# A change to a kernel

A Trainium2 kernel in Tile. Each change is traced through the code before it is run; then its result is given, and at the end why.

## The inputs

From the reference program:

~~~python
D_MODEL = 1024
BATCH = 1
SEQ = 512
DEPTH = 1
DEC_BATCH = 1
DEC_SEQ = 2048
PAST_LEN = 128
N_HEADS = 8
QK_NOPE = 64
QK_ROPE = 32
V_DIM = 64
Q_RANK = 256
KV_RANK = 128
ATTN_W = N_HEADS * V_DIM
Q_BLOCK = 128
ROPE_THETA = 10000.0
SSM_W = D_MODEL // 2
SSM_GROUP = 16
SSM_GROUPS = SSM_W // SSM_GROUP
SSM_STATE = 64
N_DIR = 2
DT_MIN = 1e-3
DT_MAX = 1e-1
IN_W = Q_RANK + KV_RANK + QK_ROPE + SSM_W
MIX_W = ATTN_W + SSM_W
D_FF = 4 * D_MODEL
EPS = 1e-6
kernel_name = "hymba_s5_mla_encoder"
_first_inputs = setup_inputs
_narrow_inputs = setup_inputs
~~~

The reference program's inputs, by name, type and shape:

~~~text
x_prompt: float32 [1, 512, 1024]
x_sample: float32 [1, 2048, 1024]
norm1_g: float32 [1, 1024]
w_in: float32 [1, 1024, 928]
q_norm_g: float32 [1, 256]
w_uq: float32 [1, 256, 768]
kv_norm_g: float32 [1, 128]
w_ukv: float32 [1, 128, 1024]
lam_re: float32 [1, 2, 32, 64]
lam_im: float32 [1, 2, 32, 64]
log_dt: float32 [1, 2, 32]
b_re: float32 [1, 2, 32, 64, 16]
b_im: float32 [1, 2, 32, 64, 16]
c_re: float32 [1, 2, 32, 16, 64]
c_im: float32 [1, 2, 32, 16, 64]
d_skip: float32 [1, 512]
w_glu: float32 [1, 512, 512]
b_glu: float32 [1, 512]
attn_out_g: float32 [1, 512]
ssm_out_g: float32 [1, 512]
w_out: float32 [1, 1024, 1024]
norm2_g: float32 [1, 1024]
w_mlp1: float32 [1, 1024, 4096]
w_mlp2: float32 [1, 4096, 1024]
final_g: float32 [1024]
~~~

## The kernel

This version passes the check below. Parts that the changes do not touch are left out, as marked.

~~~python
from contextlib import ExitStack
import numpy as np
import concourse.bass as bass
import concourse.tile as tile
from concourse import mybir
F32 = mybir.dt.float32
F32R = mybir.dt.float32r
AF = mybir.ActivationFunctionType
ALU = mybir.AluOpType
AX = mybir.AxisListType
PSUM = bass.MemoryType.PSUM
D = 1024
TP, TS = 512, 2048
T = TP + TS
NB = T // 512
# ... lines 16 to 18 left out
SCALE = 1.0 / float(np.sqrt(96.0))
NJ = 322
FF = 4096
NG = 2
# ... lines 23 to 25 left out
WAIT = 14
DVE_SUM = (2, 4)
POOL_X = ()
GLU_AT = 20
GLU_LAG = 0.0
QB = 1
# ... lines 32 to 38 stand in the diff
QR = 2
E_STT = False
N2, N3 = 10, 6
K_AT = 2
S0, S1 = 5, 30
S0F = 9
# ... lines 45 to 63 left out
WAIT2 = 10
NW, NW2 = 4, 4
LP = 100
N2A = 2
QKV = [("k", 0), ("q", 4), ("v", 0), ("q", 5), ("k", 1), ("v", 1), ("q", 0), ("k", 2), ("v", 2), ("q", 1),
       ("k", 3), ("v", 3), ("q", 2), ("q", 3)]
# ... lines 70 to 76 stand in the diff
SPY = 1
MANUAL = (ENG.PE, ENG.Activation, ENG.DVE, ENG.Pool, ENG.SP)
def order(n):
    return np.arange(n).reshape(n // 8, 8).T.reshape(-1)
def result(gen):
    while True:
# ... lines 83 to 86 left out
def paced(state):
    while state:
# ... lines 89 to 96 left out
class Later:
# ... lines 98 to 101 left out
    def add(self, n, f):
        while len(self.due) < n:
            self.due.append([])
        self.due[n - 1].append(f)
    def step(self):
        for f in self.due.pop(0) if self.due else ():
            f()
class Weights:
    DMA, HI, LO = 6, 4, 3
    def __init__(self, build, pool, raw_pool, srcs):
        self.build, self.pool, self.raw_pool, self.srcs = build, pool, raw_pool, srcs
        self.raw, self.tiles = {}, {}
        self.n = [0, 0, 0]
        self.clock = self.used = 0
    def load(self, upto):
        while self.n[0] < min(upto, len(self.srcs)):
            raw = self.raw_pool.tile([128, 4, 128], F32, tag="wr", name="wr")
            self.build.dma(raw, self.srcs[self.n[0]][0])
            self.raw[self.n[0]] = raw
            self.n[0] += 1
    def cast(self, upto):
        while self.n[1] < min(upto, len(self.srcs)):
            i = self.n[1]
            self.load(i + 1)
            wh = self.pool.tile([128, 4, 128], F32R, tag="wh", name="wh")
            wl = self.pool.tile([128, 4, 128], F32R, tag="wl", name="wl")
            self.build.hi(wh, self.raw[i])
            self.tiles[i] = (wh, wl)
            self.n[1] += 1
    def rest(self, upto):
        while self.n[2] < min(upto, len(self.srcs)):
            i = self.n[2]
            self.cast(i + 1)
            wh, wl = self.tiles[i]
            self.build.lo(wl, self.raw.pop(i), wh, self.srcs[i][1])
            self.n[2] += 1
    def tick(self):
        c = self.clock
        if c % 1 == 0:
            self.rest(int(c) + self.LO)
# ... lines 142 to 145 left out
    def take(self):
        self.rest(self.used + 1)
        self.used += 1
        return self.tiles.pop(self.used - 1)
class Build:
# ... lines 151 to 153 left out
    def dma(self, out, in_):
        self.nc.sync.dma_start(out=out, in_=in_)
    def hi(self, out, in_, **kw):
        self.nc.scalar.activation(out, in_, AF.Copy, **kw)
    def lo(self, out, in_, hi, eng=None):
        (eng or self.nc.vector).tensor_tensor(out, in_, hi.bitcast(F32), ALU.subtract)
    def mm3(self, ps, wh, wl, xh, xl, start=True, stop=True):
        mm = self.nc.tensor.matmul
        mm(ps, wh, xh, start=start, stop=False)
        mm(ps, wh, xl, start=False, stop=False)
        mm(ps, wl, xh, start=False, stop=stop)
    def pool(self, es, side, name, bufs, psum=False):
        kw = {"space": PSUM} if psum else {}
        return es.enter_context(self.tc.tile_pool(name=name, bufs=bufs, side=side, **kw))
    def constants(self, pool):
# ... lines 169 to 178 left out
        self.g1, self.g2, self.gf = gn[:, 0:8], gn[:, 8:16], gn[:, 16:24]
        nc.vector.tensor_scalar(gn[:, 28:32], gn[:, 28:32], 0.5, None, ALU.mult)
        self.gm, self.gq, self.gkv = gn[:, 24:32], gn[:, 32:34], gn[:, 34:35]
    def columns(self, sq, dim, ps_pool, sp, ptag, keep=None, by=None):
# ... lines 183 to 187 left out
        c = sp.tile([128, n], F32, tag="stcol", name="stcol") if keep is None else keep
# ... lines 189 to 206 left out
    def rstd(self, sq, dim, ps_pool, sp, ptag, keep=None, by=None):
        c = yield from self.columns(sq, dim, ps_pool, sp, ptag, keep, by)
        for _ in range(RS):
            yield
        return self.spread(c, ps_pool, ptag)
    def load_w(self, pool, raw_pool, name, nk, cols, step, gains=None, between=None):
        wh = pool.tile([128, nk, cols], F32R, name=name + "h")
        wl = pool.tile([128, nk, cols], F32R, name=name + "l")
        for k in range(0, nk, step):
            raw = raw_pool.tile([128, step, cols], F32, tag="wraw", name="wraw")
            self.dma(raw, self.i[name][:, k:k + step])
            if between is not None:
                between(k)
            if gains is None:
                self.hi(wh[:, k:k + step], raw)
                self.lo(wl[:, k:k + step], raw, wh[:, k:k + step])
                continue
            for j in range(step):
                g = gains[:, k + j:k + j + 1]
                self.hi(wh[:, k + j], raw[:, j], scale=g)
                self.nc.vector.scalar_tensor_tensor(wl[:, k + j], raw[:, j], g, wh[:, k + j].bitcast(F32),
                                                    ALU.mult, ALU.subtract)
        return wh, wl
    def ssum(self, x, n, sp, tag):
        nc = self.nc
        w = x.shape[-1]
        sq = sp.tile([128, n, w], F32, tag=tag, name=tag)
# ... lines 234 to 236 left out
        while m > 1:
# ... lines 238 to 240 left out
    def project_u(self, es):
        nc = self.nc
        S = "right"
        wp = self.pool(es, S, "uw", 1)
        rp = self.pool(es, S, "ur", UR)
        xr = self.pool(es, S, "ux", 2)
        xp = self.pool(es, S, "uh", UH)
        op = self.pool(es, S, "uo", 3)
        sp = self.pool(es, S, "us", 1)
        pm = self.pool(es, S, "up", 6, True)
        pst = self.pool(es, S, "uq", 1, True)
        xh, xl = [], []
        def split_x(k):
            h_ = xp.tile([128, 512], F32R, tag="xh", name="xh")
            l_ = xp.tile([128, 512], F32R, tag="xl", name="xl")
            self.hi(h_, x[:, k])
            self.lo(l_, x[:, k], h_)
            xh.append(h_)
            xl.append(l_)
# ... lines 260 to 263 left out
        wh, wl = self.load_w(wp, rp, "w_u", 8, 512, 1, self.g1, first_x)
        yield 0.0
        for b in range(NB):
            if b:
                x = xr.tile([128, 8, 512], F32, tag="x", name="x")
                xh, xl = [], []
# ... lines 270 to 273 left out
            acc = sp.tile([128, 512], F32, tag="acc", name="acc", bufs=2)
            add = nc.vector if b in DVE_SUM else nc.gpsimd
            for k in range(8):
                sq = acc if k == 0 else sp.tile([128, 512], F32, tag="sq", name="sq", bufs=4)
# ... lines 278 to 280 left out
            r = result(self.rstd(acc, D, pst, sp, "stat", self.rsc[:, b]))
            rs = sp.tile([128, 512], F32, tag="rs", name="rs", bufs=2)
            nc.scalar.activation(rs, r, AF.Copy)
            self.dma(self.rs1[b:b + 1], rs[0:1])
            for ms in ((0, 1), (2, 3)):
                todo = [(m, pm.tile([128, 512], F32, tag="mm", name="mm")) for m in ms]
                for k in range(8):
                    for m, ps in todo:
                        c = slice(128 * m, 128 * m + 128)
                        self.mm3(ps, wh[:, k, c], wl[:, k, c], xh[k], xl[k], k == 0, k == 7)
# ... lines 291 to 302 left out
    def project_qkv(self, es):
        nc = self.nc
        S = "right"
        wp = self.pool(es, S, "qw", 1)
        sp = self.pool(es, S, "qs", 1)
        op = self.pool(es, S, "qo", QO)
        pm = self.pool(es, S, "qp", 3, True)
        rp = self.pool(es, S, "qr", QR)
# ... lines 311 to 321 stand in the diff
                    for k in range(0, 8, 2):
                        x = xr.tile([128, 2, 256], F32, tag="x", name="x")
                        self.dma(x, self.i["xT"][:, k:k + 2, 256 * n:256 * n + 256])
                        xs[n] += [x[:, 0], x[:, 1]]
            def latents(b):
# ... lines 327 to 361 stand in the diff
                                self.hi(d, ps)
                            else:
                                nc.vector.tensor_tensor(d, ps, rs[0:mm, t0:t0 + 256], ALU.mult)
                        later.add(2, out)
                while later:
                    later.step()
                    yield 0.4
            load_x(0)
# ... lines 370 to 382 stand in the diff
        def step(cost):
            later.step()
            return cost
        tok = slice(b * 512, (b + 1) * 512)
        cq_t = sp.tile([128, 512], F32, tag="cos", name="cos")
        sn_t = sp.tile([128, 512], F32, tag="sin", name="sin")
        sk_t = sp.tile([64, 512], F32, tag="sik", name="sik")
        self.dma(cq_t, self.i["cosT"][:, tok])
        self.dma(sn_t, self.i["sinT"][:, tok])
        self.dma(sk_t[32:64], self.i["sinK"][:, tok])
        tmp = lambda n: sp.tile([128, 512], F32, tag=f"r{n}", name=f"r{n}")
        sq = [tmp(n) for n in range(3)]
        for k in (2, 0, 1):
# ... lines 396 to 402 stand in the diff
                try:
                    next(r)
                except StopIteration as e:
                    r = e.value
# ... lines 407 to 423 stand in the diff
            via = turn[0] % PT == 0
            t = {}
            def first():
                t["o"] = o = op.tile(shape, F32R, tag="qk", name="qk")
                t["hl"] = h_, l_ = parts(o)
                t["x"] = ps
                if via:
                    t["x"] = op.tile([128, 512], F32, tag="ev", name="ev")
                    S.activation(t["x"], ps, AF.Copy)
                self.hi(h_, view(t["x"]))
            def second():
                self.lo(t["hl"][1], view(t["x"]), t["hl"][0], GP if via else V)
            later.add(EV, first)
            later.add(EV + 1, second)
            later.add(EV + 3, lambda: store(t["o"].bitcast(F32)))
        def put_rows(ps, store):
            put(ps, [128, 2, 512], lambda o: (o[:, 0], o[:, 1]), lambda x: x, store)
        kr = c[3]
        t1, t2 = tmp(0)[0:32], tmp(1)[0:32]
        ko = op.tile([32, 2, 512], F32R, tag="ro", name="kro", bufs=1)
        V.tensor_tensor(t1, kr[0:32], cq_t[0:32], ALU.mult)
        V.tensor_tensor(t2, kr[32:64], sk_t[32:64], ALU.mult)
        V.tensor_tensor(t1, t1, t2, ALU.add)
        later.add(1, lambda: self.hi(ko[:, 0], t1))
        later.add(2, lambda: self.lo(ko[:, 1], t1, ko[:, 0]))
        later.add(4, lambda: self.dma(self.Kr[b], ko.bitcast(F32)))
        yield step(1.2)
        rp_ = []
# ... lines 452 to 468 stand in the diff
                    c_, s_ = tmp(2 * m - 8), tmp(2 * m - 7)
                    later.add(EV, lambda c_=c_, ps=ps: V.tensor_tensor(c_, ps, cq_t, ALU.mult))
                    later.add(EV, lambda s_=s_, ps=ps: V.tensor_tensor(s_, ps, sn_t, ALU.mult))
                    rp_.append((c_, s_))
                    if m == 5:
                        (c1, s1), (c2, s2) = rp_
                        later.add(EV + 1, lambda: GP.tensor_tensor(c1, c1, s2, ALU.subtract))
                        later.add(EV + 1, lambda: GP.tensor_tensor(c2, c2, s1, ALU.add))
                        def rope(r_, x):
                            o = op.tile([128, 2, 512], F32R, tag="ro", name="qr", bufs=1)
                            self.hi(o[:, 0], x)
                            later.add(2, lambda: self.lo(o[:, 1], x, o[:, 0], GP))
# ... lines 481 to 483 left out
            yield step(1.1)
            yield step(1.1)
        while later:
            yield step(0.8)
# ... lines 488 to 496 left out
    def ssm_prep(self, kp, tp):
        nc = self.nc
        V, S = nc.vector, nc.scalar
        def t32(name, pool=tp, n=32):
            return pool.tile([128, n], F32, name=name)
# ... lines 502 to 509 stand in the diff
        V.tensor_tensor(zi, lim, dt, ALU.mult)
        S.activation(er, zr, AF.Exp)
        q, r = t32("q"), t32("r")
        V.tensor_scalar(q, zi, float(1 / (2 * np.pi)), 12582912.0, ALU.mult, ALU.add)
        V.tensor_scalar(q, q, 12582912.0, None, ALU.subtract)
        c1 = 6.28125
        c2 = float(np.float32(np.round((2 * np.pi - c1) * 2 ** 21) / 2 ** 21))
        c3 = float(np.float32(2 * np.pi - c1 - c2))
# ... lines 518 to 521 left out
        sn, cs = t32("sn"), t32("cs")
        S.activation(sn, r, AF.Sin)
        S.activation(cs, r, AF.Sin, scale=0.5)
# ... lines 525 to 533 left out
        while w < 8:
            bc = lambda c: P[:, c, :, w:w + 1].to_broadcast([128, 32, w])
            sl = slice(1, w + 1)
            dl = slice(w + 1, 2 * w + 1)
# ... lines 538 to 540 left out
        e8 = tp.tile([128, 2, 32], F32, name="e8")
        ca, sa = cs, sn
        for s in range(3):
            t1 = t32("sqa")
            dst_c, dst_s = (e8[:, 0], e8[:, 1]) if s == 2 else (t32(f"c{s}"), t32(f"s{s}"))
# ... lines 546 to 561 left out
        bc = lambda c: e8[:, c].unsqueeze(2).to_broadcast([128, 32, 8])
# ... lines 563 to 565 left out
        den, am = t32("den"), t32("am")
# ... lines 567 to 585 left out
        for d in range(2):
            ds = slice(64 * d, 64 * d + 64)
            V.tensor_copy(self.Cz[ds, 0, :, d], C[ds, 0])
            V.tensor_scalar(self.Cz[ds, 1, :, d], C[ds, 1], -1.0, None, ALU.mult)
        self.Dc = kp.tile([128, 32], F32, name="Dc")
        self.dma(self.Dc, self.i["Dm"])
        self.mask = kp.tile([128, NJ], F32, name="mask")
        self.dma(self.mask, self.i["mask"])
        self.Es = kp.tile([128, 2, 32, ES], F32, name="Es")
# ... lines 595 to 602 stand in the diff
        while w < 512:
            if w < ES:
                bc = lambda c: st_[:, c].unsqueeze(2).to_broadcast([128, 32, w])
                self.cmul(E[:, 0, :, w:2 * w], E[:, 1, :, w:2 * w], E[:, 0, :, 0:w], E[:, 1, :, 0:w],
                          bc(0), bc(1), (te[:, 0, :, 0:w], te[:, 1, :, 0:w]), (V, nc.gpsimd))
            else:
                n = EW.index(w)
                V.tensor_copy(self.Ek[:, n, 0:2], st_)
                V.tensor_scalar(self.Ek[:, n, 2], st_[:, 1], -1.0, None, ALU.mult)
            t1, nx = t32("sqe"), tp.tile([128, 2, 32], F32, tag="nx", name="nx")
            V.tensor_tensor(t1, st_[:, 1], st_[:, 1], ALU.mult)
            V.tensor_tensor(nx[:, 0], st_[:, 0], st_[:, 0], ALU.mult)
            V.tensor_tensor(nx[:, 0], nx[:, 0], t1, ALU.subtract)
            V.scalar_tensor_tensor(nx[:, 1], st_[:, 0], 2.0, st_[:, 1], ALU.mult, ALU.mult)
            V.tensor_copy(st_, nx)
            w *= 2
            yield
    def ssm(self, es):
        tc, nc = self.tc, self.nc
        V, S, GP, PE = nc.vector, nc.scalar, nc.gpsimd, nc.tensor
        L = "left"
        bp = self.pool(es, L, "sb", 1)
        wp = self.pool(es, L, "sw", 2)
        gp = self.pool(es, L, "sg", 2)
        ps_y = self.pool(es, L, "spy", 1, True)
        Ub = [bp.tile([128, NJ], F32, name=f"U{n}") for n in range(2)]
        for u in Ub:
            V.memset(u[:, 64:65], 0.0)
            V.memset(u[:, 321:322], 0.0)
        def prep(gb):
            gs = slice(NG * gb, NG * gb + NG)
            shp = [128, NG, 8, 16]
            bh = lambda x: x.unsqueeze(3).to_broadcast(shp)
            bt = lambda x: x.unsqueeze(2).to_broadcast(shp)
            flat = lambda x: x.rearrange("p c g t h -> p c g (t h)")
            t = {}
            def products(key, pool, tab, mat, sub, add):
                ar, ai = bh(tab[:, 0, gs]), bh(tab[:, 1, gs])
                br, bi = bt(mat[0]), bt(mat[1])
                def first():
                    t[key] = pool.tile([128, 2, NG, 8, 16], F32, tag=key, name=key)
                    t["tm"] = bp.tile([128, 2, NG, 8, 16], F32, tag="tm", name="tm")
# ... lines 645 to 651 left out
            def skip():
                t["dd"] = bp.tile([128, NG, 16], F32, tag="dd", name="dd")
                V.tensor_tensor(t["dd"], self.ident[:, 0:16].unsqueeze(1).to_broadcast([128, NG, 16]),
                                self.Dc[:, gs].unsqueeze(2).to_broadcast([128, NG, 16]), ALU.mult)
                C = t["C"]
                GP.tensor_tensor(C, self.Cz[:, :, gs, 0], self.Cz[:, :, gs, 1], ALU.add)
            def kernel_rows():
                Mf = flat(t["M"])
                t["kw"] = kw = ps_y.tile([128, NG, 2, 16], F32, tag="y", name="kw")
                for g in range(NG):
                    gg = NG * gb + g
                    z = kw[0:16, g, 1]
                    PE.matmul(kw[:, g], Mf[:, 0, g], self.Cz[:, 0, gg], start=True, stop=False)
                    for c in range(2):
                        PE.matmul(z, Mf[:, c, g, 112:128], self.Cz[:, c, gg, 0], start=False, stop=False)
                    PE.matmul(z, self.ident[:, 0:16], t["dd"][:, g], start=False, stop=False)
                    PE.matmul(kw[:, g], Mf[:, 1, g], self.Cz[:, 1, gg], start=False, stop=True)
            def rows_out():
                t["ws"] = bp.tile([128, NG, 2, 16], F32, tag="ws", name="ws")
                V.tensor_copy(t["ws"], t["kw"])
            W = self.Wd[gb]
            def store():
                for g in range(NG):
# ... lines 675 to 677 left out
            def spread():
                t["T"] = wp.tile([128, NG, 128], F32, tag="T", name="T")
                for g in range(NG):
                    src = bass.AP(tensor=W.tensor, offset=W.offset + g * 3840, ap=[[16, 8], [240, 16], [1, 128]])
                    self.dma(t["T"][:, g], src)
            def turn():
                t["tr"] = ps_y.tile([128, 2, NG, 128], F32, tag="y", name="tr")
                for c in range(2):
                    for g in range(NG):
                        PE.transpose(t["tr"][:, c, g], flat(t["M"])[:, c, g], self.ident)
            def turned():
                t["Mt"] = wp.tile([128, 2, NG, 128], F32, tag="Mt", name="Mt")
                self.hi(t["Mt"], t["tr"])
            t["C"] = C = bp.tile([128, 2, NG, 16], F32, tag=f"C{gb % 2}", name="C")
            m = products("M", bp, self.pin, (self.bb[:, 0, gs], self.bb[:, 1, gs]), ALU.subtract, ALU.add)
            o = products("O", wp, self.pout, (C[:, 0], C[:, 1]), ALU.subtract, ALU.add)
            stages = [(-5 + n, f) for n, f in enumerate(m)] + [(1.5, skip)]
            stages += [(4, kernel_rows), (6, rows_out), (8, store), (12, spread), (14, turn), (16, turned)]
            stages += [(2.5 + 1.2 * n, f) for n, f in enumerate(o)]
            return t, sorted(stages, key=lambda s: s[0])
        def group(gg, t):
            g = gg % NG
            m_, g8 = gg // 8, gg % 8
            U = Ub[gg % 2]
            s = {}
            def load():
                src = self.uT[m_][16 * g8:16 * g8 + 16].rearrange("h t j -> t h j")
                self.dma(U[:, 0:64], src[:, :, 0:64])
                self.dma(U[:, 65:321], src[:, :, 64:320])
            def start():
                s["E"] = gp.tile([128, 3, NJ], F32, tag="E", name="E")
                S.activation(s["E"][:, 0:2, 0:ES], self.Es[:, :, gg], AF.Copy)
            def scaled(n):
                w = EW[n]
                k = min(w, NJ - w)
                E = s["E"]
                er, ei, en = (self.Ek[:, n, c, gg:gg + 1] for c in range(3))
                s["te"] = te = bp.tile([128, 2, 2, 128], F32, tag="te", name="te")
                S.activation(te[:, 1, 0, 0:k], E[:, 1, 0:k], AF.Copy, scale=en)
                S.activation(te[:, 1, 1, 0:k], E[:, 0, 0:k], AF.Copy, scale=ei)
                S.activation(te[:, 0, :, 0:k], E[:, 0:2, 0:k], AF.Copy, scale=er)
            def doubled(n):
                w = EW[n]
                k = min(w, NJ - w)
                GP.tensor_tensor(s["E"][:, 0:2, w:w + k], s["te"][:, 0, :, 0:k], s["te"][:, 1, :, 0:k], ALU.add)
            def rest():
                S.activation(s["E"][:, 2], s["E"][:, 1], AF.Copy, scale=-1.0)
            def decay():
                s["dec"] = gp.tile([128, NJ], F32, tag="dec", name="dec")
                S.activation(s["dec"], self.mask, AF.Copy, scale=self.r8[:, gg:gg + 1])
# ... lines 728 to 734 stand in the diff
                Sv, E, r, x = s["S"][:, :, 0:NJ], s["E"], s["r"], s["x"]
# ... lines 736 to 755 stand in the diff
                V.tensor_tensor(x, Yv, E[:, 0:1].to_broadcast([128, 2, NJ]), ALU.mult)
                V.tensor_tensor(Yv, Yv, E[:, 1:3], ALU.mult)
                V.tensor_tensor(x[:, ::-1], Yv, x[:, ::-1], ALU.add)
            def outer():
                O, x = flat(t["O"]), s["x"]
# ... lines 761 to 767 stand in the diff
            def store():
                self.dma(self.gT[m_][16 * g8:16 * g8 + 16].rearrange("h t j -> t h j"), s["ge"])
            flat = lambda x: x.rearrange("p c g t h -> p c g (t h)")
            stages = [(-8, load), (-10, start)]
# ... lines 772 to 779 stand in the diff
        for _, f in first:
            f()
        yield "u0"
        ps_s = self.pool(es, L, "sps", 1, True)
        events = []
        for gb in range(1, G // NG):
            mats[gb], stages = prep(gb)
            events += [(20 * gb - 10 + s, 1, gb, f) for s, f in stages]
        for gg in range(G):
            events += [(10 * gg + 10 + s, 0, gg, f) for s, f in group(gg, mats[gg // NG])]
        now = 0.0
        for s, _, _, f in sorted(events, key=lambda e: e[0]):
            while now + SLOT <= s:
# ... lines 793 to 795 left out
    def load_glu(self, k):
        self.dma(self.w_raw, self.i["w_glu"][:, k])
        self.hi(self.w_glu[0][:, k], self.w_raw)
        self.lo(self.w_glu[1][:, k], self.w_raw, self.w_glu[0][:, k])
    def glu(self, es, wp):
        nc = self.nc
        V, S, GP = nc.vector, nc.scalar, nc.gpsimd
        L = "left"
        gp = self.pool(es, L, "gg", 2)
        op = self.pool(es, L, "go", 1)
        pm = self.pool(es, L, "gps", 2, True)
        pn = self.pool(es, L, "gpn", 1, True)
        wh, wl = self.w_glu
        bg = wp.tile([128, 4], F32, name="bg")
# ... lines 810 to 820 left out
        def split(b, k):
# ... lines 822 to 824 left out
            self.hi(gh[b][:, k], g[b][:, k])
            self.lo(gl[b][:, k], g[b][:, k], gh[b][:, k])
        def keep(b, m, t):
            o = op.tile([128, 2, 512], F32R, tag="o", name="o", bufs=2)
            g_ = self.gm[:, 4 + m:5 + m]
            self.hi(o[:, 0], t, scale=g_)
            V.scalar_tensor_tensor(o[:, 1], t, g_, o[:, 0].bitcast(F32), ALU.mult, ALU.subtract)
            self.dma(self.sT[b][:, :, m], o.bitcast(F32))
            if m == 0:
                acc[b] = op.tile([128, 512], F32, tag="acc", name="acc", bufs=2)
                S.activation(acc[b], t, AF.Square, scale=0.5)
                return
            sq = op.tile([128, 512], F32, tag="sq", name="sq", bufs=2)
            S.activation(sq, t, AF.Square, scale=0.5)
# ... lines 839 to 843 left out
        for k in range(4):
            split(0, k)
        for b in range(NB):
            for m in range(4):
                c = slice(128 * m, 128 * m + 128)
                ps = pm.tile([128, 512], F32, tag="mm", name="mm")
                for k in range(4):
                    self.mm3(ps, wh[:, k, c], wl[:, k, c], gh[b][:, k], gl[b][:, k], k == 0, k == 3)
                t = op.tile([128, 512], F32, tag="th", name="th", bufs=3)
                S.activation(t, ps, AF.Tanh, scale=0.5, bias=bg[:, m:m + 1])
                V.scalar_tensor_tensor(t, t, 1.0, g[b][:, m], ALU.add, ALU.mult)
                if b + 1 < NB:
                    split(b + 1, m)
# ... lines 857 to 863 left out
            if b + 2 < NB:
                load(b + 2)
        if SB == NB:
            result(self.columns(acc[NB - 1], 512, pn, op, "n", self.rss[:, NB - 1]))
    def attention(self, es):
        tc, nc = self.tc, self.nc
        V, S, GP, PE = nc.vector, nc.scalar, nc.gpsimd, nc.tensor
        R = "right"
        cp = self.pool(es, R, "tc", 1)
# ... lines 873 to 877 left out
        Vt = [cp.tile([128, 16, 3, 64], F32R, name=f"V{n}") for n in range(2)]
        Kt = [cp.tile([97, 4, 2, 512], F32R, name=f"K{n}") for n in range(2)]
        onesel = cp.tile([128, 2, 128], F32, name="onesel")
# ... lines 881 to 887 left out
        def load_q(job, pool=qp):
            q = pool.tile([97, 2, 2, 512], F32R, tag="q", name="q")
            (h, b, _, n), (h2, b2, _, _) = job
            for part, rows in ((self.Qn, slice(0, 64)), (self.Qr, slice(64, 96))):
                src = part[b:b2 + 1, h] if n > 1 else part[b, h:h2 + 1:2]
# ... lines 893 to 906 left out
        def maxpass(job, q):
            mx = ep.tile([128, 8, 4], F32, tag="mx", name="mx", bufs=2)
            nc_ = job[0][3]
            for i in range(8):
                h, _, c0, _ = job[i // 4]
                for c in range(nc_):
# ... lines 913 to 918 left out
                    PE.matmul(ps, q[0:96, i // 4, 0, i % 4 * 128:i % 4 * 128 + 128],
# ... lines 920 to 922 left out
            if nc_ > 1:
                m1 = ep.tile([128, 8], F32, tag="m1", name="m1", bufs=2)
# ... lines 925 to 929 left out
            PE.transpose(ps[0:8, 0:128], m1, self.ident)
            nm = ep.tile([8, 128], F32R, tag="nm", name="nm", bufs=2)
            S.activation(nm, ps[0:8, 0:128], AF.Copy, scale=-1.0)
# ... lines 933 to 942 left out
        def tick(a=None, i=0):
            st["n"] += 1
            n = st["n"]
            if a is not None:
                k, q = Kt[a.e], a.q
                b, ks = a.c0 + i // 4, slice(i % 4 * 128, i % 4 * 128 + 128)
                ps = ps_s.tile([128, 512], F32, tag="s", name="s")
                PE.matmul(ps, k[0:96, b, 1, ks], q[0:96, 0], start=True, stop=False)
                PE.matmul(ps, k[0:96, b, 0, ks], q[0:96, 1], start=False, stop=False)
                PE.matmul(ps, k[0:97, b, 0, ks], q[0:97, 0], start=False, stop=True)
                ph = pp.tile([128, 512], F32R, tag="ph", name="ph")
                pl = pp.tile([128, 512], F32R, tag="pl", name="pl")
                S.activation(ps, ps, AF.Exp, scale=SCALE)
                self.hi(ph, ps)
# ... lines 957 to 960 left out
            for _ in range(2):
                if not ready or ready[0][0] >= n:
                    break
                _, o, j, h_, l_ = ready[0]
# ... lines 965 to 970 left out
                ready.pop(0)
                v, t = Vt[o.e], 4 * o.c0 + j
                vb = v[:, t, 0:2] if o.e else v[:, t, 1:3]
                PE.matmul(o.A, v[:, t, o.e:o.e + 2].rearrange("p a d -> p (a d)"), h_,
                          start=(j == 0), stop=(j == o.n - 1))
                PE.matmul(o.B, vb.rearrange("p a d -> p (a d)"), l_, start=(j == 0), stop=False)
# ... lines 977 to 979 left out
            while late:
                o, j, ps_, h_, l_ = late.pop(0)
# ... lines 982 to 1043 left out
        for _ in maxpass(jobs[0], qs[0]):
# ... lines 1045 to 1077 left out
        self.nc.scalar.activation(t, x, AF.Square, scale=scale)
# ... lines 1079 to 1091 left out
    def attention_half(self, b, h, l, pp):
        nc = self.nc
        V, S, GP = nc.vector, nc.scalar, nc.gpsimd
# ... lines 1095 to 1100 left out
        for _ in range(AW if b < 2 else 4):
# ... lines 1102 to 1106 left out
        for _ in range(AW2):
# ... lines 1108 to 1114 left out
        for _ in range(AW3):
            yield
        later = Later()
# ... lines 1118 to 1129 left out
    def split(self, k, x, h, l, acc, scale=1.0):
# ... lines 1131 to 1135 left out
        for _ in range(NWA if b < 2 else NW):
# ... lines 1137 to 1139 left out
        row = (self.mr if tag == "rr" else self.mt).tile([128, 512], F32, tag=tag, name="r")
# ... lines 1141 to 1148 left out
    def mlp_pre(self, b, hx, pp, wo, loaded=None, tail=()):
        V = self.nc.vector
# ... lines 1151 to 1156 left out
        half = attention()
        for _ in tail:
# ... lines 1159 to 1162 left out
        wait = WAIT if b < 2 else WAIT2
# ... lines 1164 to 1181 left out
        for k0 in (4, 0):
            for m in range(8):
                ps = pp.tile([128, 512], F32, tag="p", name="ps")
                wh, wl = wo.take()
# ... lines 1186 to 1208 left out
        for _ in range(NW2A if b < 2 else NW2):
# ... lines 1210 to 1214 left out
        later = Later()
# ... lines 1216 to 1229 left out
    def mlp(self, b, side, last_in=None):
        nc = self.nc
        V, S, GP = nc.vector, nc.scalar, nc.gpsimd
        hs, ls, xa = self.streams[b]
        later = []
        todo = None
        def step():
            nonlocal todo
            for f in later.pop(0) if later else ():
                f()
            self.ws.tick()
            if todo is None:
                todo = side()
            if todo is not None:
                next(todo, None)
        def hidden():
            ps = self.mp.tile([128, 512], F32, tag="p", name="ps")
            for k0 in (0, 4):
                wh, wl = self.ws.take()
# ... lines 1249 to 1279 left out
        for f in range(nf):
            z = yield from hidden()
            zs.append(z)
            if f % 2 == 0 and f:
                yield from project(zs[f - 2:f], None)
        while todo is not None and next(todo, todo) is not todo:
            yield 1.28
        acc = self.mt.tile([128, 512], F32, tag="acc", name="acc", bufs=1)
# ... lines 1288 to 1292 left out
        last = Later() if b == NB - 1 else None
        yield from project(zs[nf - 2:nf], acc, last)
        if last is not None:
            last.step()
        self.sq = acc
    def mlp_tail(self, b, pp):
        xa = self.streams[b][2]
        for _ in range((TAIL_WAIT if b else 2) if b + 1 < NB else 1):
            yield
        r = yield from self.rstd(self.sq, D, pp, self.mt, "p")
        yield
        for k in range(8):
            self.nc.vector.scalar_tensor_tensor(xa[:, k], xa[:, k], self.gf[:, k:k + 1], r, ALU.mult, ALU.mult)
            n = 1 if b == NB - 1 else 2
# ... lines 1307 to 1310 left out
        P, V = self.nc.gpsimd, self.nc.vector
# ... lines 1312 to 1321 left out
    def mlps(self):
        self.streams = {}
        with ExitStack() as es, ExitStack() as es_r:
            L = "left"
# ... lines 1326 to 1341 left out
            def sides(b):
                nonlocal hr, wo
                if hr is None:
# ... lines 1345 to 1347 left out
                    wp = self.pool(es_r, "right", "wo", 5)
                    rp = self.pool(es_r, "right", "wor", 5)
                    self.mp = self.pool(es_r, "right", "mpr", 6, True)
                    wo = Weights(self, wp, rp, self.w_list("out") * 3)
                def gen():
                    if b > 1:
                        yield from self.mlp_tail(b - 1, mp)
                        yield from (None for _ in range(40))
                    if b + 1 < NB:
                        yield from self.mlp_pre(b + 1, hr if b % 2 else hl, mp, wo)
                return gen()
            loaded = {0: self.pre_load(0, hl)}
            for b in range(NB):
                if b < 2:
# ... lines 1362 to 1364 left out
                    yield from costed(self.mlp_pre(b, hl, mp, self.ws, loaded[b], tail))
                elif b not in self.streams:
                    yield "attend"
                    yield from costed(sides(b - 1))
                def last_in(b=b):
                    loaded[b + 1] = self.pre_load(b + 1, hl)
                yield from self.mlp(b, lambda b=b: sides(b), last_in if b == 0 else None)
            yield from costed(self.mlp_tail(NB - 1, mp))
    def scratch(self):
# ... lines 1374 to 1376 left out
        self.gT = d([4, 128, 8, NJ], F32, name="gT")
        self.Ks = d([NB, H, 64, 2, 512], F32, name="Ks")
        self.Qn = d([NB, H, 64, 2, 512], F32, name="Qn")
        self.Qr = d([NB, H, 32, 2, 512], F32, name="Qr")
        self.Kr = d([NB, 32, 2, 512], F32, name="Kr")
        self.Vs = d([NB, 4, 128, 8, 128], F32, name="Vs")
        self.Wd = [d([NG, 16, 15, 16], F32, name=f"Wd{g}") for g in range(G // NG)]
        self.rs1 = d([NB, 512], F32, name="rs1")
        self.aT = [d([128, 4, 512], F32, name=f"aT{b}") for b in range(NB)]
        self.sT = [d([128, 2, 4, 512], F32, name=f"sT{b}") for b in range(NB)]
        self.sums = [d([8, 512], F32, name=f"sum{b}") for b in range(NB)]
    def left(self, upto):
        yield PREP_AT
        with ExitStack() as gl:
            with ExitStack() as keep:
                kp = self.pool(keep, "left", "sk", 1)
                with ExitStack() as es:
                    yield from self.ssm_prep(kp, self.pool(es, "left", "st", 1))
                with ExitStack() as es:
                    yield from self.ssm(es)
            wp = self.pool(gl, "left", "gw", 1)
            self.w_glu = [wp.tile([128, 4, 512], F32R, name="w_glu" + c) for c in "hl"]
            self.w_raw = wp.tile([128, 512], F32, name="w_raw")
            yield from self.glu(gl, wp)
        if upto < 4:
            return
        yield from self.mlps()
    def right(self, upto):
        self.rsc = self.rsc_pool.tile([128, NB, 4], F32, name="rsc")
        self.rss = self.rsc_pool.tile([128, SB, 4], F32, name="rss")
        with ExitStack() as es:
            yield from self.project_u(es)
# ... lines 1409 to 1414 left out
        with ExitStack() as es:
            yield from self.attention(es)
# ... lines 1417 to 1429 left out
def drive(state, flags):
    while state:
# ... lines 1432 to 1449 left out
def layouts(inputs):
    f = {k: np.asarray(v) for k, v in inputs.items()}
    A = np.ascontiguousarray
    xs = [f["x_prompt"][0][order(TP)], f["x_sample"][0][order(TS)]]
    x = np.concatenate(xs, 0)
# ... lines 1455 to 1459 left out
    d["w_c"] = A(np.concatenate([w[:, :, 0:384], kr, kr[:, :, 16:32], kr[:, :, 0:16]], 2))
    uq = f["w_uq"][0].reshape(2, 128, 8, 96).transpose(1, 0, 2, 3)
    d["w_uq"] = A(np.concatenate([uq[..., 0:64].reshape(128, 2, 512), uq[..., 64:80].reshape(128, 2, 128),
                                  uq[..., 80:96].reshape(128, 2, 128)], 2))
    kv = f["w_ukv"][0].reshape(1, 128, 8, 128).transpose(1, 0, 2, 3)
    d["w_ukv"] = A(np.concatenate([kv[..., 0:64].reshape(128, 1, 512), kv[..., 64:].reshape(128, 1, 512)], 2))
    col = lambda v: v.reshape(-1, 128).T
    d["gains"] = A(np.concatenate([col(f["norm1_g"][0]), col(f["norm2_g"][0]), col(f["final_g"]),
                                   col(f["attn_out_g"][0]), col(f["ssm_out_g"][0]), col(f["q_norm_g"][0]),
                                   col(f["kv_norm_g"][0]), np.zeros((128, 1), np.float32)], 1))
    pos = np.concatenate([order(TP), order(TS)]).astype(np.float32)
    inv = (np.float32(10000.0) ** (-np.arange(0, 32, 2, dtype=np.float32) / np.float32(32))).astype(np.float32)
    ang = inv[:, None] * pos[None, :]
    cos, sin = np.cos(ang).astype(np.float32), np.sin(ang).astype(np.float32)
    d["cosT"] = A(np.tile(cos, (8, 1)))
    d["sinT"] = A(np.tile(sin, (8, 1)))
    d["sinK"] = A(np.concatenate([-sin, sin], 0))
    d["ident"] = np.eye(128, dtype=np.float32)
# ... lines 1478 to 1492 stand in the diff
    d["w_out"] = A(f["w_out"][0].reshape(8, 128, 8, 128).transpose(2, 1, 0, 3))
    d["w1"] = A(f["w_mlp1"][0].reshape(8, 128, 32, 128).transpose(2, 1, 0, 3))
    d["w2"] = A(f["w_mlp2"][0].reshape(32, 128, 8, 128))
    return d
def finish(yT):
    y = np.asarray(yT).transpose(1, 0, 2).reshape(D, T).T
    outs = []
    for y_, n in ((y[:TP], TP), (y[TP:], TS)):
        o = np.empty((1, n, D), np.float32)
        o[0, order(n)] = y_
        outs.append(o)
    return tuple(outs)
def kernel(**inputs):
    import concourse.bacc as bacc
    from concourse.bass_utils import run_bass_kernel_spmd
# ... lines 1508 to 1516 left out
~~~

## The check

Each version is built for the chip and then run in the instruction-level simulator with its race detector on. The run must end, and the outputs must be finite and agree with the reference within bounds. A version can fail by a data race, a semaphore race, a deadlock, NaN or inf, wrong values, a read of memory that it has not written, or a refusal by the build. The simulator fills memory that was never written with NaN and refuses most reads of bytes that still belong to an earlier tile. Tile gives a tile its slot at its first write; tiles of one tag take their slots in the order in which the code first writes them, while other ready work may be reordered; a deadlock over slots is found when the kernel is built.

## Change 1, to the kernel above

~~~diff
--- before.py
+++ after.py
@@ -32,7 +32,6 @@
 SPARE = True
 PT = 2
 MX = 3
-HB = 10
 SSM_COST = 6.5
 V_AT = 6
 UR = 3
@@ -70,7 +69,7 @@
 UH = 10
 QO = 2
 QP = 3
-CX = 4
+CX = 8
 CB = 1
 A1_COST = 5.2
 DEC_SB = True
@@ -311,11 +310,16 @@
         with ExitStack() as es_c:
             cp = self.pool(es_c, S, "cw", 1)
             xr = self.pool(es_c, S, "cx", CX)
-            xp = self.pool(es_c, S, "ch", HB)
-            wh, wl = self.load_w(cp, rp, "w_c", 8, 448, 1, self.g1)
-            kvh, kvl = self.load_w(wp, rp, "w_ukv", 1, 1024, 1)
-            uqh, uql = self.load_w(wp, rp, "w_uq", 2, 768, 1)
-            c, xs, normed = {}, {}, [-1]
+            w = cp.tile([128, 8, 448], F32, name="w_c")
+            for k in range(8):
+                raw = rp.tile([128, 448], F32, tag="wraw", name="wraw")
+                self.dma(raw, self.i["w_c"][:, k])
+                nc.scalar.activation(w[:, k], raw, AF.Copy, scale=self.g1[:, k:k + 1])
+            ukv = wp.tile([128, 1, 1024], F32, name="w_ukv")
+            self.dma(ukv, self.i["w_ukv"])
+            uq = wp.tile([128, 2, 768], F32, name="w_uq")
+            self.dma(uq, self.i["w_uq"])
+            c, xs = {}, {}
             def load_x(n):
                 if n < 2 * NB:
                     xs[n] = []
@@ -327,35 +331,21 @@
                 later = Later()
                 rs = cp.tile([128, 512], F32, tag="rs", name="rs")
                 self.dma(rs, self.rs1[b:b + 1].to_broadcast([128, 512]))
+                c[b] = [None] * 4
                 for n in (2 * b, 2 * b + 1):
                     t0 = 256 * (n % 2)
-                    x, xh, xl = xs.pop(n), [], []
-                    for k in range(8):
-                        h_ = xp.tile([128, 256], F32R, tag="xh", name="xh")
-                        l_ = xp.tile([128, 256], F32R, tag="xl", name="xl")
-                        self.hi(h_, x[k])
-                        later.add(1, lambda k=k, h_=h_, l_=l_: self.lo(l_, x[k], h_))
-                        xh.append(h_)
-                        xl.append(l_)
-                        later.step()
-                        yield 0.4
-                    later.step()
+                    x = xs.pop(n)
                     load_x(n + 1)
                     for m in (2, 0, 1, 3):
                         mm = 64 if m == 3 else 128
                         ps = pm.tile([128, 512], F32, tag="mm", name="mm")[0:mm, 0:256]
-                        w_ = slice(128 * m, 128 * m + mm)
                         for k in range(8):
-                            self.mm3(ps, wh[:, k, w_], wl[:, k, w_], xh[k], xl[k], k == 0, k == 7)
+                            nc.tensor.matmul(ps, w[:, k, 128 * m:128 * m + mm], x[k], start=k == 0, stop=k == 7)
                             if k % 2:
                                 later.step()
-                                yield 0.65
+                                yield 0.85
                         if n == 2 * b:
-                            while m < 3 and normed[0] < b - 1:
-                                yield 0.65
-                            if m == 2:
-                                c[b] = [None] * 4
-                            c[b][m] = sp.tile([128, 512], F32, tag=f"c{m}", name=f"c{m}", bufs=2 if m == 3 else 1)
+                            c[b][m] = sp.tile([128, 512], F32, tag=f"c{m}", name=f"c{m}", bufs=2)
                         def out(m=m, mm=mm, ps=ps, t0=t0):
                             d = c[b][m][0:mm, t0:t0 + 256]
                             if m < 3:
@@ -370,13 +360,14 @@
             yield 1.0
             yield from latents(0)
             for b in range(NB - 1):
-                part = self.qkv(b, c, normed, sp, op, pm, (kvh, kvl, uqh, uql))
+                part = self.qkv(b, c, sp, op, pm, (ukv, uq))
                 yield from paced([[0.0, 0, part, None], [0.0, 1, latents(b + 1), None]])
-        yield from self.qkv(NB - 1, c, normed, sp, op, pm, (kvh, kvl, uqh, uql))
-    def qkv(self, b, c, normed, sp, op, pm, weights):
+        yield from self.qkv(NB - 1, c, sp, op, pm, (ukv, uq))
+    def qkv(self, b, c, sp, op, pm, weights):
         nc = self.nc
         V, S, GP = nc.vector, nc.scalar, nc.gpsimd
-        kvh, kvl, uqh, uql = weights
+        mm = nc.tensor.matmul
+        ukv, uq = weights
         cols = lambda m: slice(m * 128, (m + 1) * 128)
         later = Later()
         c = c.pop(b)
@@ -396,7 +387,6 @@
             S.activation(sq[k], c[k], AF.Square)
             yield 0.5
         GP.tensor_tensor(sq[0], sq[0], sq[1], ALU.add)
-        split = {}
         for n, (ks, gains, dim) in enumerate((((2,), self.gkv, 128), ((0, 1), self.gq, 256))):
             r = self.rstd(sq[ks[0]], dim, pm, sp, "mm", None, self.rsc[:, b])
             while True:
@@ -407,17 +397,8 @@
                     break
                 yield 0.8
             for j, k in enumerate(ks):
-                ch = sp.tile([128, 512], F32R, tag=f"ch{k}", name=f"ch{k}")
-                cl = sp.tile([128, 512], F32R, tag=f"cl{k}", name=f"cl{k}")
                 V.scalar_tensor_tensor(c[k], c[k], gains[:, j:j + 1], r, ALU.mult, ALU.mult)
-                split[k] = ch, cl
-                later.add(1, lambda ch=ch, k=k: self.hi(ch, c[k]))
-                later.add(2, lambda cl=cl, ch=ch, k=k: self.lo(cl, c[k], ch))
                 yield step(0.8)
-        for _ in range(3):
-            yield step(0.6)
-        normed[0] = b
-        (ckh, ckl), cq = split[2], [split[0], split[1]]
         turn = [0]
         def put(ps, shape, parts, view, store):
             turn[0] += 1
@@ -452,17 +433,17 @@
         for kind, m in QKV:
             ps = pm.tile([128, 512], F32, tag="mm", name="mm")
             if kind == "k":
-                self.mm3(ps, kvh[:, 0, cols(m)], kvl[:, 0, cols(m)], ckh, ckl)
+                mm(ps, ukv[:, 0, cols(m)], c[2], start=True, stop=True)
                 put_rows(ps, lambda o, m=m: self.dma(self.Ks[b][2 * m:2 * m + 2], o))
             elif kind == "v":
                 tt = slice(m * 128, (m + 1) * 128)
-                self.mm3(ps, ckh[:, tt], ckl[:, tt], kvh[:, 0, 512:], kvl[:, 0, 512:])
+                mm(ps, c[2][:, tt], ukv[:, 0, 512:], start=True, stop=True)
                 put(ps, [128, 4, 4, 64], lambda o: (o[:, :, 1:3], o[:, :, 0:4:3]),
                     lambda x: x.rearrange("p (a e d) -> p a e d", a=4, e=2),
                     lambda o, m=m: self.dma(self.Vs[b][m], o.rearrange("p a (e s) d -> p (a e) (s d)", e=2)))
             else:
                 for k in range(2):
-                    self.mm3(ps, uqh[:, k, cols(m)], uql[:, k, cols(m)], *cq[k], k == 0, k == 1)
+                    mm(ps, uq[:, k, cols(m)], c[k], start=k == 0, stop=k == 1)
                 if m < 4:
                     put_rows(ps, lambda o, m=m: self.dma(self.Qn[b][2 * m:2 * m + 2], o))
                 else:
@@ -502,8 +483,6 @@
         par = tp.tile([128, 3, 32], F32, name="par")
         self.dma(par, self.i["par"])
         lre, lim, ldt = par[:, 0], par[:, 1], par[:, 2]
-        sgn = t32("sgn", n=1)
-        self.dma(sgn, self.i["sgn"])
         dt, zr, zi, er = t32("dt"), t32("zr"), t32("zi"), t32("er")
         S.activation(dt, ldt, AF.Exp)
         V.tensor_tensor(zr, lre, dt, ALU.mult)
@@ -595,8 +574,7 @@
         self.Ek = kp.tile([128, len(EW), 3, 32], F32, name="Ek")
         E, te = self.Es, tp.tile([128, 2, 32, 16], F32, name="te")
         st_ = tp.tile([128, 2, 32], F32, name="step")
-        V.tensor_copy(st_[:, 0], e8[:, 0])
-        V.tensor_scalar(st_[:, 1], e8[:, 1], sgn[:, 0:1], None, ALU.mult)
+        V.tensor_copy(st_, e8)
         V.memset(E[:, 0, :, 0], 1.0)
         V.memset(E[:, 1, :, 0], 0.0)
         w = 1
@@ -728,7 +706,8 @@
             def inner():
                 s["S"] = ps_s.tile([128, 2, 512], F32, tag="S", name="S")
                 for c in range(2):
-                    PE.matmul(s["S"][:, c, 0:NJ], t["Mt"][:, c, g], U, start=True, stop=True)
+                    PE.matmul(s["S"][0:64, c, 0:NJ], t["Mt"][:, c, g, 0:64], U, start=True, stop=True)
+                    PE.matmul(s["S"][64:128, c, 0:NJ], t["Mt"][:, c, g, 64:128], U[:, ::-1], start=True, stop=True)
             def rotate():
                 s["r"] = gp.tile([128, 2, NJ], F32, tag="r", name="r", bufs=1)
                 s["x"] = gp.tile([128, 2, NJ], F32, tag="x", name="x")
@@ -736,20 +715,13 @@
                 V.tensor_tensor(r, Sv, E[:, 0:1].to_broadcast([128, 2, NJ]), ALU.mult)
                 V.tensor_tensor(x, Sv, E[:, 2:0:-1], ALU.mult)
                 V.tensor_tensor(r, x[:, ::-1], r, ALU.add)
-            def scan(back):
+            def scan(c):
                 dec = s["dec"]
-                if not back:
+                if c == 0:
                     s["Y"] = gp.tile([128, 2 * NJ + 2], F32, tag="Y", name="Y", bufs=1)
-                    V.memset(s["Y"][:, 1:2 * NJ + 1:2 * NJ - 1], 0.0)
-                rf, Y = s["r"].rearrange("p c j -> p (c j)"), s["Y"]
-                for c in (1, 0) if back else (0, 1):
-                    f_, e_ = slice(c * NJ, c * NJ + NJ), c * NJ + NJ
-                    if back:
-                        b_ = slice(e_ - 1, c * NJ - 1 if c else None, -1)
-                        V.tensor_tensor_scan(Y[64:128, b_], dec[64:128, ::-1], rf[64:128, b_], 0.0, ALU.mult, ALU.add)
-                    else:
-                        V.tensor_tensor_scan(Y[0:64, 2 + c * NJ:2 + e_], dec[0:64], rf[0:64, f_], 0.0,
-                                             ALU.mult, ALU.add)
+                    V.memset(s["Y"][:, 1:2], 0.0)
+                V.tensor_tensor_scan(s["Y"][:, 2 + c * NJ:2 + c * NJ + NJ], dec, s["r"][:, c], 0.0,
+                                     ALU.mult, ALU.add)
             def unrotate():
                 Yv = s["Y"][:, 1:2 * NJ + 1].rearrange("p (c j) -> p c j", c=2)
                 E, x = s["E"], s["x"]
@@ -761,7 +733,8 @@
                 s["y"] = yp = ps_y.tile([128, NJ], F32, tag="y", name="yp")
                 PE.matmul(yp, t["T"][:, g], U, start=True, stop=False)
                 for c in range(2):
-                    PE.matmul(yp, O[:, 1 - c, g], x[:, 1 - c], start=False, stop=c == 1)
+                    PE.matmul(yp, O[0:64, 1 - c, g], x[0:64, 1 - c], start=False, stop=False)
+                    PE.matmul(yp, O[64:128, 1 - c, g], x[64:128, 1 - c, ::-1], start=False, stop=c == 1)
             def gelu():
                 s["ge"] = gp.tile([128, NJ], F32, tag="ge", name="ge")
                 S.activation(s["ge"], s["y"], AF.Gelu_apprx_tanh)
@@ -772,8 +745,8 @@
             step = 9.0 / len(EW)
             for n in range(len(EW)):
                 stages += [(-9.5 + step * n, lambda n=n: scaled(n)), (-9.5 + step * (n + 0.6), lambda n=n: doubled(n))]
-            stages += [(-0.4, rest), (-3.2, decay), (0, inner), (2, rotate), (4.5, lambda: scan(False)),
-                       (5.5, lambda: scan(True)), (6.5, unrotate), (9, outer), (11, gelu), (13, store)]
+            stages += [(-0.4, rest), (-3.2, decay), (0, inner), (2, rotate), (4.5, lambda: scan(0)),
+                       (5.5, lambda: scan(1)), (6.5, unrotate), (9, outer), (11, gelu), (13, store)]
             return stages
         mats = {}
         mats[0], first = prep(0)
@@ -1478,15 +1451,13 @@
     dn = lambda v: v.transpose(0, 2, 1).reshape(128, 32)
     ldt = np.broadcast_to(f["log_dt"][0][:, None, :], (2, 64, 32)).reshape(128, 32)
     d["par"] = A(np.stack([dn(f["lam_re"][0]), dn(f["lam_im"][0]), ldt], 1))
-    d["sgn"] = np.repeat(np.array([[1.0], [-1.0]], np.float32), 64, 0)
     d["Bm"] = A(np.stack([f[k][0].transpose(0, 2, 1, 3).reshape(128, 32, 16) for k in ("b_re", "b_im")], 1))
     d["Cm"] = A(np.stack([f[k][0].transpose(0, 3, 1, 2).reshape(128, 32, 16) for k in ("c_re", "c_im")], 1))
     d["Dm"] = np.zeros((128, 32), np.float32)
     d["Dm"][0:16] = f["d_skip"][0].reshape(32, 16).T
     mask = np.ones((128, NJ), np.float32)
-    mask[:, [64, 321]] = 0.0
-    mask[0:64, [0, 65]] = 0.0
-    mask[64:128, [63, 320]] = 0.0
+    mask[0:64, [64, 321, 0, 65]] = 0.0
+    mask[64:128, [257, 0, 258, 1]] = 0.0
     d["mask"] = mask
     d["w_glu"] = A(f["w_glu"][0].reshape(4, 128, 512).transpose(1, 0, 2))
     d["b_glu"] = A(f["b_glu"][0].reshape(4, 128).T)
~~~

### Trace

1. The hunks in order.
- `HB` is removed and `CX` goes from 4 to 8 (pool "cx", tag "x").
- `project_qkv` loads: `w` [128,8,448] F32 through tag "wraw"; `ukv` and `uq` come by plain DMA; pool "ch" and `normed` go.
- `latents`: plain F32 matmuls on `x[k]`; tags `c0`..`c3` all get `bufs=2`; the `normed` wait is removed.
- `qkv`: tags `ch*`/`cl*` go; matmuls read `c[k]`, `ukv` and `uq` directly.
- `ssm_prep` and `layouts`: `sgn` goes; `st_` is a copy of `e8`.
- `inner`: two matmuls per `c`, into partitions 0:64 and 64:128 of PSUM tag "S", the second on `U[:, ::-1]`.
- `scan(c)`: one forward scan over 128 partitions; the memset shrinks to `Y[:, 1:2]`.
- `outer`: each K=128 matmul into `yp` (tag "y") becomes two K=64 matmuls.
- The stage list and `mask` are changed to match.

2. Slots of "x". `load_x(n)` makes four tiles of [128,2,256]. `xs.pop(n)` is followed by `load_x(n + 1)` before the matmuls that read chunk n, so 4 + 4 = 8 tiles are live, which equals `CX = 8`. Chunk n+2 needs the slots of chunk n, and its load is written after the readers of chunk n. The last chunk is n = 9, where `if n < 2 * NB` skips the load. There is no cycle over this tag.

3. Slots of `c0`..`c3`. Does the removal of `normed` let block b+1 take a slot that `qkv(b)` still reads? With `bufs=2`, block b is read while block b+1 is written in the other slot. Block b+2 is written only in the next trip of `for b in range(NB - 1)`, after `paced` has run out `part`, whose tail is `while later: yield step(0.8)`. `c[b] = [None] * 4` now stands at the head of `latents`, ahead of every `c[b][m] = ...`. `c.pop(b)` removes only key b. Both column halves (`t0` = 0, 256) are still written by `out`.

4. Weights and space. `w[:, k]` is written for k = 0..7 before `latents(0)`. All new matmuls have both operands in F32 in SBUF, with N at most 512.
- Freed per partition: half of `w_c` 14336 B, half of `w_ukv` 4096, half of `w_uq` 6144, "ch" 20480, `ch*`/`cl*` 12288, and in the two slots of tag "wraw" 4608.
- Added: "cx" 8192, `c0`..`c2` 6144.

The footprint shrinks.

5. `inner`. For c = 0 both matmuls write bank 0 of "S", and for c = 1 bank 1, since each `c` holds 512 fp32. Both have K = 128 from partition 0 and differ only in output partitions, so they are column tiles 0 and 64. The Trainium skill, "PSUM — Partial Sum Buffer", allows different column tiles into one bank on disjoint partitions. It also limits the clearing by `start=True` to the written quadrants, 0-1 for the first matmul and 2-3 for the second. Each matmul is its own group, and all 128 × 322 elements that `rotate` reads are written. The Trainium skill does not say whether a moving operand may step by -1, so `U[:, ::-1]` stays an open question for the build.

6. Mask and scan. The zero columns of `U` are 64 and 321. Reversed index i = 321 - j maps them to 257 and 0. The old backward starts, 63 and 320, map to 258 and 1. The new row `[257, 0, 258, 1]` agrees.
- `Y` has 646 columns. `scan(0)` writes 2..323, `scan(1)` writes 324..645, and the memset writes column 1.
- `unrotate` reads 1..644, all of it written. Column 0 is never read.
- For c = 1, position 0 is column 323, the last output of `scan(0)`. Forward, that is j = 321, where the decay is masked and `U` is 0, so the value is 0.
- Backward, column 323 is the state at i = 321 (j = 0), which is not zero. It lands at `x[64:128, :, 0]`, which `outer` reverses into `yp` column 321.

Is column 321 used? `store` sends `ge` to `gT`, which has NJ columns. The GLU load is left out. In the old code the memset `1:2*NJ+1:2*NJ-1` covered columns 1 and 644, and the backward read for c = 0 at j = 321 was column 322, where the backward scan wrote c = 1, j = 0. That was the same kind of stray value in the same padding column, so column 321 is a separator and not a token.

7. Shift and sign. After the shift, reversed position i holds the state from i - 1, which is j + 1. The old backward read gave `Y[j+1]` likewise. At i = 258 (j = 63) the state comes from i = 257, which is masked and has zero input, so the prompt starts clean. With both halves running in rising index, the rotation by `E` has the same sign on all partitions, which fits dropping `sgn`. `st_` and `e8` are both [128,2,32]. The lines that declare the inputs (1508 to 1516) are left out; the key and its only printed DMA go together.

8. `outer`. `yp` is [128, 322] F32, 1288 B per partition, in one bank. The sequence for each group is:
- `PE.matmul(yp, t["T"][:, g], U, start=True, stop=False)`, K = 128.
- `O[0:64, 1, g]` with `x[0:64, 1]`, rows from partition 0.
- `O[64:128, 1, g]` with `x[64:128, 1, ::-1]`, rows from partition 64.
- The same pair for index 0, with the last at `stop=True`.

The Trainium skill, "TensorE: Matmul & The Clock Gate", takes the row tile from the operands' start partition, so the tiles alternate 0, 64, 0, 64. It states that matmuls in distinct row groups run concurrently, a few ns apart. In-order start and end does not keep their writes from overlapping.

9. Do the two row tiles collide? Both write all 128 partitions × 322 columns of the same bank. The Trainium skill, "PSUM — Partial Sum Buffer", says different row tiles cannot access one bank at the same time and that software must synchronise them. It reports error 1004 at four or more columns per matmul. No instruction, wait or manual edge stands between the two lines of the loop. Tile gives two TensorE instructions queue order only, which is not enough across row tiles, and the two matmuls share one tile rather than having one each. The old code had only K = 128 matmuls here, so the hazard is new. It arises at gg = 0, the first `outer`, and at every later group.

10. Weighing. Steps 2 to 7 close on slots, space, written bytes and values. The reversed moving operand could be refused at build, which would come earlier, but no rule against it is stated. The conflict in step 9 follows from the printed lines on every schedule. The forecast is a PSUM bank conflict in `yp` between the row-0 and row-64 matmuls of `outer`, reported as a data race. A build refusal is second, and this code as it stands passes only if something orders the two row tiles.

Verdict before the run: it fails with a data race (chance of passing: 24 in 100).

### Result

The version failed with a data race.

~~~text
PsumBankConflict: PSUM bank conflict (core 0): PE WRITE(yp_1681) and the earlier PE WRITE(yp_1681) both use PSUM bank 0, partitions 0-31, and nothing orders them: the earlier instruction is PE instruction #566 and engine PE is only synchronized with PE instructions through #553. PSUM collision: two Tensor Engine matmuls from different row tiles (stationary operands at SBUF partitions 0 and 64, tiling mode 64x128) write the same PSUM bank quadrant (partitions 0-127 and 0-127) without ordering. The PE array runs different row tiles of one tiling mode concurrently; on trn2 this is NRT error 1004 (PSUM_COLLISION) at 4 or more fp32 columns per matmul and silently wrong sums at 1-2 columns.
Prior Instruction I-1683 :  PE Matmult wait:S[DVE_49]>=261 out=[dt.float32@yp_1681_set:[[322, 128], [1, 322]]] in=[dt.float32@x_1590_set+322:[[644, 64], [1, 322]], dt.float32@O_622_set+256:[[512, 64], [1, 128]]] start_tensor_calc=False stop_tensor_calc=False tile_size=(64, 128) tile_position=(0, 0) 
Current Instruction I-1684 :  PE Matmult out=[dt.float32@yp_1681_set:[[322, 128], [1, 322]]] in=[dt.float32@x_1590_set+41859:[[644, 64], [-1, 322]], dt.float32@O_622_set+33024:[[512, 64], [1, 128]]] start_tensor_calc=False stop_tensor_calc=False tile_size=(64, 128) tile_position=(64, 0) 
~~~

## Trying a fix

Step 9 found this: I-1683 and I-1684 are the c = 0 pair in `outer`, row tiles 0 and 64 writing `yp_1681`, bank 0. The repair reverses the backward half's `x` in `unrotate`, so one K = 128 matmul per `c` suffices again.

~~~diff
--- before.py
+++ after.py
@@ -725,8 +725,9 @@
             def unrotate():
                 Yv = s["Y"][:, 1:2 * NJ + 1].rearrange("p (c j) -> p c j", c=2)
-                E, x = s["E"], s["x"]
-                V.tensor_tensor(x, Yv, E[:, 0:1].to_broadcast([128, 2, NJ]), ALU.mult)
+                E, r, x = s["E"], s["r"], s["x"]
+                V.tensor_tensor(r, Yv, E[:, 0:1].to_broadcast([128, 2, NJ]), ALU.mult)
                 V.tensor_tensor(Yv, Yv, E[:, 1:3], ALU.mult)
-                V.tensor_tensor(x[:, ::-1], Yv, x[:, ::-1], ALU.add)
+                V.tensor_tensor(x[0:64, ::-1], Yv[0:64], r[0:64, ::-1], ALU.add)
+                V.tensor_tensor(x[64:128, ::-1, ::-1], Yv[64:128], r[64:128, ::-1], ALU.add)
             def outer():
                 O, x = flat(t["O"]), s["x"]
@@ -734,6 +735,5 @@
                 PE.matmul(yp, t["T"][:, g], U, start=True, stop=False)
                 for c in range(2):
-                    PE.matmul(yp, O[0:64, 1 - c, g], x[0:64, 1 - c], start=False, stop=False)
-                    PE.matmul(yp, O[64:128, 1 - c, g], x[64:128, 1 - c, ::-1], start=False, stop=c == 1)
+                    PE.matmul(yp, O[:, 1 - c, g], x[:, 1 - c], start=False, stop=c == 1)
             def gelu():
                 s["ge"] = gp.tile([128, NJ], F32, tag="ge", name="ge")
~~~

Every matmul into `yp` now has K = 128, so no second row tile exists. `r` is free after `scan(1)`; holding the product there lets `x` be written reversed without overlapping its source. No tile is added, and `r` is last read in `unrotate`, ahead of the next `rotate`. The new risks are the two negative steps in one output and later faults, such as wrong values, that the first stop hid. A pass is likely. Chance of passing: 84 in 100.

The patched version passed the check.

The run confirms that, without row tiles in `outer`, the conflict is gone and no later fault shows in the simulator; the patched version was not run on a chip. The patch cures the fault. It gives up the K = 64 split in `outer` and costs one more vector instruction per group, with `r` held until `unrotate`. The new `inner`, forward scan and mask stay. The two hunks were tested only together.

## Why change 1 failed

Row tiles of one tiling mode run concurrently and may not write one bank quadrant without ordering. The Trainium skill, "PSUM — Partial Sum Buffer", leaves that ordering to software. The kernel before the change was safe because these matmuls spanned all 128 rows. By the message and the skill, a chip would raise error 1004 for the failing version (not run).

The trace in hindsight. Steps 8 and 9 decided it, naming the pair and the rule that the message reports. Two sentences say too much. Step 1 says that each K=128 matmul into `yp` becomes two, while the one on `t["T"][:, g]` stays whole, as step 8 lists. Step 5 says that the two matmuls of `inner` differ only in output partitions, while they also read different columns of `Mt`, and the second reads `U` reversed.

The doubt of steps 5 and 10 over a step of -1 is settled for the build: I-1684 carries `[-1, 322]`, and the patched version keeps `U[:, ::-1]` in `inner`; on a chip it was not run. In the build and the simulator the patched version met no fault in the slots, space, written bytes and values that steps 2 to 7 weigh, nor in the column tiles of `inner`. Step 6 inferred that column 321 is a separator without the left-out GLU load; step 7 rested on left-out input declarations, and step 3 on the left-out body of `paced`.

To carry over. When two matmuls of one tiling mode take operands from different row tiles, as the halves of a matmul split along K do, check whether they write the same PSUM bank and quadrant with only queue order between them: row tiles run concurrently.
